# A change to a kernel

A Trainium2 kernel in Tile for eight cores. Each change is traced through the code before it is run; then its result is given, and at the end why.

## The inputs

From the reference program:

~~~python
D_MODEL = 2048
BATCH = 1
SEQ = 512
DEPTH = 1
CHUNK = 64
N_MIXERS = 2
N_RWKV = (DEPTH + N_MIXERS - 1) // N_MIXERS
N_MAMBA = DEPTH // N_MIXERS
RWKV_HEAD = 64
RWKV_HEADS = D_MODEL // RWKV_HEAD
LORA_DECAY = 96
LORA_ICLR = 96
LORA_VALUE = 64
LORA_GATE = 256
GN_EPS = 64e-5
SSM_INNER = 2 * D_MODEL
SSM_HEAD = 64
SSM_HEADS = SSM_INNER // SSM_HEAD
SSM_GROUPS = 8
SSM_HPG = SSM_HEADS // SSM_GROUPS
SSM_STATE = 128
SSM_CONV = 4
SSM_BC = SSM_GROUPS * SSM_STATE
SSM_CONV_DIM = SSM_INNER + 2 * SSM_BC
SSM_PROJ = SSM_INNER + SSM_CONV_DIM + SSM_HEADS
FFN_HIDDEN = 5504
FFN_CONV = 3
RMS_EPS = 1e-6
N_MOD = 6
kernel_name = "rwkv7_mamba2_convffn_sandwich_adaln_trunk"
~~~

The reference program's inputs, by name, type and shape, before any split over the cores:

~~~text
x: bfloat16 [1, 512, 2048]
c: bfloat16 [1, 2048]
ada_w: bfloat16 [2048, 12288]
ada_b: bfloat16 [12288]
ada_table: bfloat16 [1, 12288]
norm_mix_pre: bfloat16 [1, 2048]
norm_mix_post: bfloat16 [1, 2048]
norm_ffn_pre: bfloat16 [1, 2048]
norm_ffn_post: bfloat16 [1, 2048]
rwkv_mu: bfloat16 [1, 6, 2048]
rwkv_w_rkv: bfloat16 [1, 3, 2048, 2048]
rwkv_w0: bfloat16 [1, 2048]
rwkv_w1: bfloat16 [1, 2048, 96]
rwkv_w2: bfloat16 [1, 96, 2048]
rwkv_a0: bfloat16 [1, 2048]
rwkv_a1: bfloat16 [1, 2048, 96]
rwkv_a2: bfloat16 [1, 96, 2048]
rwkv_v0: bfloat16 [0, 2048]
rwkv_v1: bfloat16 [0, 2048, 64]
rwkv_v2: bfloat16 [0, 64, 2048]
rwkv_g1: bfloat16 [1, 2048, 256]
rwkv_g2: bfloat16 [1, 256, 2048]
rwkv_k_k: bfloat16 [1, 2048]
rwkv_k_a: bfloat16 [1, 2048]
rwkv_r_k: bfloat16 [1, 32, 64]
rwkv_ln_w: bfloat16 [1, 2048]
rwkv_ln_b: bfloat16 [1, 2048]
rwkv_w_o: bfloat16 [1, 2048, 2048]
ssm_w_in: bfloat16 [0, 2048, 10304]
ssm_conv_w: bfloat16 [0, 4, 6144]
ssm_conv_b: bfloat16 [0, 6144]
ssm_dt_bias: bfloat16 [0, 64]
ssm_a_log: bfloat16 [0, 64]
ssm_d: bfloat16 [0, 64]
ssm_norm: bfloat16 [0, 4096]
ssm_w_out: bfloat16 [0, 4096, 2048]
ffn_w_in: bfloat16 [1, 2048, 11008]
ffn_conv_w: bfloat16 [1, 3, 11008]
ffn_conv_b: bfloat16 [1, 11008]
ffn_w_out: bfloat16 [1, 5504, 2048]
~~~

## The kernel

This version passes the check below. Parts that the changes do not touch are left out, as marked.

~~~python
from contextlib import ExitStack
import ml_dtypes
import numpy as np
import concourse.bass as bass
from concourse import mybir
F = mybir.dt.float32
BF = mybir.dt.bfloat16
A = mybir.AluOpType
ACT = mybir.ActivationFunctionType
GROUPS = [list(range(8))]
ALL = ("core_a", "core_b", "hbm")
D = 2048
T = 512
EXPM05 = 0.6065306597126334
PSUM = bass.MemoryType.PSUM
# ... lines 16 to 38 left out
def _consts():
    bf = ml_dtypes.bfloat16
    p = np.arange(128)
    ident = np.eye(128, dtype=np.float32)
    same = (p[:, None] // 32) == (p[None, :] // 32)
# ... lines 44 to 46 left out
    ones_bd = ((p[:, None] // 64) == (p[None, :] // 64)).astype(np.float32)
# ... lines 48 to 56 left out
    cf = np.concatenate([low, up, id32, bd32, (p[:, None] // 8 == p[None, :] // 8) / float(D)], 1).astype(np.float32)
    sel = (p[None, :] % 8 == np.arange(8)[:, None]).astype(np.float32)
    return cb, cf, sel.astype(bf)
def kernel(tc, ins, outs):
    nc = tc.nc
    V, S, G, PE = nc.vector, nc.scalar, nc.gpsimd, nc.tensor
    out = outs[0]
    rid = nc.sync.partition_id()
# ... lines 65 to 67 left out
    sel_d = nc.inline_tensor(sel_np, name="cst_s")
    root = ExitStack()
    def pool(name, bufs=1, space=None, stack=root, side="left"):
        if space is None:
            return stack.enter_context(tc.tile_pool(name=name, bufs=bufs, side=side))
        return stack.enter_context(tc.tile_pool(name=name, bufs=bufs, space=space))
    with root:
        cp = pool("cst")
        cb = cp.tile([128, cb_np.shape[1]], BF, name="cb")
        cf = cp.tile([128, cf_np.shape[1]], F, name="cf")
        ident = cb[:, 0:128]
        m_k = cb[:, 128:512]
        ones_bd = cb[:, 512:640]
        mean_bd = cb[:, 640:768]
        id64 = cb[:, 768:832]
        cent_bd = cb[:, 832:960]
        low_bd = cb[:, 960:1088]
        sel_a, sel_b = cb[:, 1088:1144], cb[:, 1144:1200]
# ... lines 86 to 92 stand in the diff
        xr = cp.tile([128, 4, 256], BF, name="xr")
        frow = cp.tile([48, 128], BF, name="frow")
        st2 = cp.tile([128, 32], F, name="st2")
        crow = cp.tile([16, 128], BF, name="crow")
        nc.sync.dma_start(out=crow[:], in_=ins["c"].rearrange("o (k p) -> (o k) p", p=128))
        b20 = cp.tile([128, 4], F, name="b20")
        G.memset(b20[0:32, 3:4], 0.5)
        G.memset(b20[32:64, 3:4], 1.0)
        G.memset(b20[:, 0:1], 6.931471805599453)
        G.memset(b20[:, 1:2], 64e-5)
        G.memset(b20[:, 2:3], 1e-6)
        th = cp.tile([16, 128], F, name="th")
        S.activation(th[:], crow[:], ACT.Tanh, scale=0.5)
        ph = ExitStack()
        px = ExitStack()
        pps = ExitStack()
        pp = pool("prep", stack=pps)
        hp_ = pool("ph", stack=ph)
        xp = pool("px", stack=px, side="right")
        xs = [xp.tile([128, D], BF, name=f"x{tb}") for tb in range(4)]
# ... lines 113 to 122 left out
        ada_v = ins["ada_w"].rearrange("(k p) (j r c) -> r p k j c", p=128, j=6, r=8)
        bt = ins["ada_b"].rearrange("(j r c) -> r j c", j=6, r=8)
        tt_ = ins["ada_table"].rearrange("o (j r c) -> r o j c", j=6, r=8)
# ... lines 126 to 135 left out
        for tb in range(4):
# ... lines 137 to 175 left out
        cT = cp.tile([128, 16], BF, name="cT")
# ... lines 177 to 191 left out
        with tc.collective(replica_groups=GROUPS, shared_outs=[grow[:]], sems=1) as cc:
            inc = cc.remote_dma_broadcast_einops(
                grow[:], srow[:].rearrange("p j c -> p (j c)"), remote_sem=cc.sems[0], repeat="R p f -> S (R p) f")
            cc.wait_inc(cc.sems[0], inc, acquire=[grow[:]])
        for tb in range(4):
# ... lines 197 to 216 left out
        for k in range(16):
            pt = ps_t.tile([128, T], BF, name="pt")
            for tb in range(4):
                PE.transpose(pt[:, tb * 128 : (tb + 1) * 128], xs[tb][:, k * 128 : (k + 1) * 128], ident)
            if k % 8 not in (0, 3, 6):
                S.activation(hT[:, k, 8:520], pt[:], ACT.Identity, scale=g1T[:, 0, k : k + 1], bias=g1T[:, 1, k : k + 1])
            else:
                V.tensor_scalar(hT[:, k, 8:520], pt[:], g1T[:, 0, k : k + 1], g1T[:, 1, k : k + 1], op0=A.mult, op1=A.add)
            (G if k % 4 == 1 else V).tensor_tensor(xx[:, k, :], hT[:, k, 7:519], hT[:, k, 8:520], op=A.subtract)
            if k > 1:
                lora1(k - 2)
        PE.transpose(pst2[:, 128:142], vrow[96:110, :], ident[96:110, 96:110])
        V.tensor_copy(vT[:, 96:110], pst2[:, 128:142])
        w0T, a0T, kkT, kaT, lnw, lnb, rkT = (vT[:, 96 + 2 * i : 98 + 2 * i] for i in range(7))
        omka = cp.tile([128, 2], F, name="omka")
        V.tensor_scalar(omka[:], kaT, -1.0, 1.0, op0=A.mult, op1=A.add)
        S.activation(st2[:, 30:31], st[:, 7:8], ACT.Tanh)
        pa.close()
        lora1(14)
        lora1(15)
        px.close()
        ms = ExitStack()
        ms.enter_context(tc.manual_schedule(engines={mybir.EngineType.PE, mybir.EngineType.Activation, mybir.EngineType.DVE, mybir.EngineType.Pool}))
        S.activation(lab[:, 8:264], plo[:, 0:256], ACT.Copy)
        V.tensor_copy(lab[:, 264:520], plo[:, 256:512])
        ld = pp.tile([128, 2, T], F, name="ld", tag="ld")
        aT = pp.tile([128, 2, T], BF, name="aT")
        gT = pp.tile([128, 2, T], BF, name="gT")
        rT = pp.tile([128, 2, T], BF, name="rT")
        kT = pp.tile([128, 2, T], BF, name="kT")
        vvT = pp.tile([128, 2, T], BF, name="vvT")
        mp = pool("mix", bufs=6, stack=ph)
# ... lines 249 to 254 stand in the diff
        def big(name, dt=BF, p_=None):
            return (p_ or sp1).tile([128, 2, T], dt, name=name)
        kk0, sq = big("kk0"), big("sq")
        rn = sp1.tile([128, 2, T], F, name="rn")
        rnb = big("rnb")
        cs = big("cs", F)
        e1s = sp1.tile([128, 2, 16, 34], BF, name="e1s")
        G.memset(e1s[:, :, :, 0:2], 1.0)
# ... lines 263 to 269 left out
        def premix(j, m):
            pre[j, m] = mq.tile([128, 2, T], BF, name=f"q{j}{m}")
            for i in range(2):
                k = 2 * m + i
                S.activation(pre[j, m][:, i, :], xx[:, k, :], ACT.Copy, scale=muT[:, j, k : k + 1])
                done.add((j, k))
        t1s = {}
        def mix(j, m):
            t1 = pre.pop((j, m), None) or mp.tile([128, 2, T], BF, name="t1")
            for i in range(2):
                k = 2 * m + i
                if j == 1 and i and m > 1:
                    S.activation(t1[:, i, :], xx[:, k, :], ACT.Copy, scale=muT[:, j, k : k + 1])
# ... lines 283 to 285 left out
            (G if pool_ else V).tensor_tensor(t1[:], t1[:], hT[:, 2 * m : 2 * m + 2, 8:520], op=A.add)
            t1s[j, 2 * m], t1s[j, 2 * m + 1] = t1[:, 0, :], t1[:, 1, :]
        mixes = [(j, m) for j in (1, 0, 2) for m in range(8)]
        def ahead(n):
            while n > 0 and mixes:
                mix(*mixes.pop(0))
                n -= 1
        def project(j, dst, side=()):
            pr_ = [ps_r.tile([128, T], F, name=f"prk{c}") for c in range(2)]
            for k in range(16):
                for c in range(2):
                    PE.matmul(pr_[c][:], lhsT=w_rkv[:, j, k, c * 128 : (c + 1) * 128], rhs=t1s[j, k], start=(k == 0), stop=(k == 15))
                if k % 2:
                    ahead(1)
                for f in side[k : k + 1]:
                    f()
            for c in range(2):
                S.activation(dst[:, c, :], pr_[c][:], ACT.Copy)
        def s_zero():
# ... lines 305 to 310 stand in the diff
            S.activation(ld[:, c, :], pz[:], ACT.Sigmoid, bias=w0T[:, c : c + 1])
        def low_a(c):
            pz = ps_k.tile([128, T], F, name="pk")
            PE.matmul(pz[:], lhsT=a2[:, c * 128 : (c + 1) * 128], rhs=lga[:], start=True, stop=True)
            S.activation(aT[:, c, :], pz[:], ACT.Sigmoid, bias=a0T[:, c : c + 1])
        def low_g(c):
            cs_ = slice(c * 128, (c + 1) * 128)
            pz = ps_l.tile([128, T], F, name="pl")
            PE.matmul(pz[:], lhsT=g2[:, 0, cs_], rhs=lgg[:, 0, :], start=True, stop=False)
            PE.matmul(pz[:], lhsT=g2[:, 1, cs_], rhs=lgg[:, 1, :], start=False, stop=True)
            S.activation(gT[:, c, :], pz[:], ACT.Copy)
        def s_kk0():
            for c in range(2):
                V.tensor_scalar(kk0[:, c, :], kT[:, c, :], kkT[:, c : c + 1], None, op0=A.mult)
            S.activation(sq[:], kk0[:], ACT.Square)
        def s_norm():
            for c in range(2):
                pss = ps_k.tile([128, T], F, name="pk")
                PE.matmul(pss[:], lhsT=ones_bd, rhs=sq[:, c, :], start=True, stop=True)
                V.tensor_scalar(rn[:, c, :], pss[:], 1e-24, None, op0=A.max)
        def s_ln():
            S.activation(rnb[:], rn[:], ACT.Abs_reciprocal_sqrt)
        def s_cs(c):
            V.tensor_tensor_scan(cs[:, c, :], seg[:], ld[:, c, :], 0.0, op0=A.mult, op1=A.add)
        def s_exp(c):
            S.activation(e1[:, c], ch(cs[:, c, :]), ACT.Exp, scale=-EXPM05)
            S.activation(e2[:, c, :], cs[:, c, :], ACT.Exp, scale=EXPM05)
        def s_k2():
            for c in range(2):
                V.tensor_scalar(k2[:, c, :], aT[:, c, :], kaT[:, c : c + 1], omka[:, c : c + 1], op0=A.mult, op1=A.add)
# ... lines 341 to 351 left out
        def s_pw(tb):
            ts_ = slice(tb * 128, (tb + 1) * 128)
# ... lines 354 to 363 left out
        def seq(*fs):
            def run():
                for f in fs:
                    f()
# ... lines 368 to 379 left out
        lgw = hp_.tile([96, T], BF, name="lgw")
        lga = hp_.tile([96, T], BF, name="lga")
        lgg = hp_.tile([128, 2, T], BF, name="lgg")
        with tc.collective(replica_groups=GROUPS, shared_outs=[lgw[:], lga[:], lgg[:]], sems=3) as cc:
            inc = cc.remote_dma_broadcast_einops(lgw[:], lsd[44:56, :], remote_sem=cc.sems[0], repeat="R i t -> S (R i) t")
            cc.wait_inc(cc.sems[0], inc, acquire=[lgw[:]])
            inc = cc.remote_dma_broadcast_einops(lga[:], lsd[32:44, :], remote_sem=cc.sems[1], repeat="R i t -> S (R i) t")
            cc.wait_inc(cc.sems[1], inc, acquire=[lga[:]])
            inc = cc.remote_dma_broadcast_einops(lgg[:], lsd[0:32, :], remote_sem=cc.sems[2], repeat="R (h i) t -> S (R i) h t", sizes={"h": 2})
            cc.wait_inc(cc.sems[2], inc, acquire=[lgg[:]])
# ... lines 390 to 402 left out
        sp = pool("scan", stack=scs)
        pc_ = ExitStack()
        ps1 = pool("ps1", bufs=2, space=PSUM, stack=pc_)
        ps2 = pool("ps2", bufs=1, space=PSUM, stack=pc_)
        psl = pool("psl", bufs=5, space=PSUM, stack=pc_)
        pwa = sp.tile([128, 2, 16, 2, 128], BF, name="pwa", tag="pwa")
        pwb = sp.tile([128, 2, 16, 2, 128], BF, name="pwb", tag="pwb")
        pws = [pw0, pwa[:, 0], pwa[:, 1], pwb[:, 0], pwb[:, 1]]
        rh = big("rh", BF, sp)
        qz = sp.tile([128, 2, 2, T], BF, name="qz", tag="qz")
        mbd = sp.tile([128, 16, 2, 128], BF, name="mbd", tag="mbd")
        bp, kp = big("bp"), big("kp")
        rk = big("rk", BF, sp)
        pcs = sp1.tile([128, 2, 16], F, name="pcs")
        pcb = sp1.tile([128, 2, 16], BF, name="pcb")
        dp = sp.tile([128, 16, 2, 64], BF, name="dp", tag="dp")
        x0 = sp.tile([128, 4, 2, 2, 128], BF, name="x0", tag="x0")
        wu = sp.tile([128, 4, 2, 2, 128], BF, name="wu", tag="wu")
        lkr = sp.tile([128, 4, 2, 2, 384], BF, name="lkr", tag="lkr")
        tok = {nm: sp.tile([128, 4, 2, 128], BF, name="tk_" + nm) for nm in ("v", "b", "k")}
        def to_tokens(nm, srct):
# ... lines 424 to 427 left out
            if nm == "a":
                V.tensor_copy(x0[:, :, :, :, 0:64], pt[:].rearrange("p t c (q j) -> p t c q j", q=2))
            else:
                S.activation(tok[nm][:], pt[:], ACT.Copy, scale=-1.0 if nm == "b" else 1.0)
        def scores(tb):
            ts_ = slice(tb * 128, (tb + 1) * 128)
            for c in range(2):
                for par in range(2):
                    pk = ps1.tile([128, 384], F, name="p1")
                    PE.matmul(pk[:, 0:256], lhsT=kh[:, c, ts_], rhs=arz[:, par, c, tb].rearrange("p a i -> p (a i)"), start=True, stop=True)
                    PE.matmul(pk[:, 256:384], lhsT=bh[:, c, ts_], rhs=arz[:, par, c, tb, 1, :], start=True, stop=True)
                    V.tensor_tensor(lkr[:, tb, c, par, :], pk[:], m_k, op=A.mult)
        def lakv(tb):
            pv = ps1.tile([128, 2, 2, 64], F, name="p1")
            for c in range(2):
                for par in range(2):
                    PE.matmul(pv[:, c, par, :], lhsT=lkr[:, tb, c, par, 0:128], rhs=tok["v"][:, tb, c, 64 * par : 64 * par + 64], start=True, stop=True)
            S.activation(x0[:, tb, :, :, 64:128], pv[:], ACT.Copy)
        S.activation(pcs[:], cs[:, :, 31::32], ACT.Exp, scale=-EXPM05)
        V.tensor_copy(pcb[:], pcs[:])
        V.tensor_tensor(kh[:], k2[:], e2[:], op=A.mult)
        for c in range(2):
            V.tensor_tensor(ch(rh[:, c, :]), ch(rT[:, c, :]), e1[:, c], op=A.mult)
        for par in range(2):
            z = slice(64 * par, 64 * par + 64)
            for c in range(2):
                S.activation(arz[z, par, c, :, 1, :], rh[z, c, :].rearrange("p (t i) -> p t i", i=128), ACT.Copy)
        for c in range(2):
            pcbc = pcb[:, c, :].unsqueeze(2).broadcast_to([128, 16, 32])
# ... lines 457 to 462 stand in the diff
            G.memset(mbd[o, :, :, 64 * par : 64 * par + 64], 0.0)
        for c in range(2):
            G.tensor_tensor(
                dp[:, :, c, :], pcb[:, c, :].unsqueeze(2).broadcast_to([128, 16, 64]),
                id64.unsqueeze(1).broadcast_to([128, 16, 64]), op=A.mult)
        def extra(step, tb):
            n = 4 * step + tb
            if n == 0:
                to_tokens("v", vvT)
            elif n == 1:
                to_tokens("a", ah)
            elif 2 <= n < 6:
                scores(n - 2)
                lakv(n - 2)
            elif n == 8:
                to_tokens("b", bp)
            elif n == 9:
                to_tokens("k", kp)
# ... lines 481 to 487 stand in the diff
        def square(step, tb):
            cur = pws[step]
            nx = pws[step + 1]
            for f in range(2) if step < 3 else (1,):
                pn = psl.tile([128, 4, 128], F, name="pn")
                for h in range(4):
                    g = 4 * tb + h
                    PE.matmul(pn[:, h, :], lhsT=cur[:, g, 1 - f, :], rhs=cur[:, g, f, :], start=True, stop=True)
                evac(nx[:, 4 * tb : 4 * tb + 4, f, :], pn[:])
# ... lines 497 to 524 stand in the diff
        G.memset(frow[:], 0.0)
        cw = ins["ffn_conv_w"].rearrange("o t (s r c) -> r o t s c", s=2, r=8)
        cbv = ins["ffn_conv_b"].rearrange("o (s r c) -> r o s c", s=2, r=8)
        for s in range(2):
            for t in range(4):
                src = (cw[bass.ds(rid, 1), 0, t, s, :] if t < 3 else cbv[bass.ds(rid, 1), 0, s, :])
                r0 = (s * 4 + t) * 6
                nc.sync.dma_start(out=frow[r0 : r0 + 5, :], in_=src[:, 0:640].rearrange("o (k p) -> (o k) p", p=128))
                nc.sync.dma_start(out=frow[r0 + 5 : r0 + 6, 0:48], in_=src[:, 640:688])
        def load_w_in(q):
            ks = slice(4 * q, 4 * q + 4)
            for s in range(2):
# ... lines 537 to 559 stand in the diff
        pss_ = pool("pss", bufs=1, space=PSUM, stack=pg)
        ps4 = pool("ps4", bufs=1, space=PSUM, stack=pg)
        pf = ExitStack()
        psm = pool("psm", bufs=1, space=PSUM, stack=pf)
        pMN = psm.tile([128, 4, 2, 2, 2, 64], F, name="pMN")
# ... lines 565 to 575 stand in the diff
                            rs = slice(32 * cc_, 32 * cc_ + 32)
                            z = slice(64 * par, 64 * par + 64)
                            Bt = tok["b"][rs, tb, c, 64 * par : 64 * par + 64]
                            Kt = tok["k"][rs, tb, c, 64 * par : 64 * par + 64]
                            Vt = tok["v"][rs, tb, c, 64 * par : 64 * par + 64]
                            if op == 0:
                                PE.matmul(pMN[z, cc_, v, 0, c], lhsT=wu[rs, tb, c, par, 0:64], rhs=Bt, start=False, stop=False, skip_group_check=True)
                            elif op == 1:
# ... lines 584 to 597 stand in the diff
            ts_ = slice(tb * 128, (tb + 1) * 128)
            for par in range(2):
                z = slice(64 * par, 64 * par + 64)
# ... lines 601 to 695 stand in the diff
        yc2 = sp.tile([128, 2, T], BF, name="yc2", tag="x0")
        rsb = sp.tile([128, 2, T], BF, name="rsb", tag="wu")
        ybf = big("ybf", BF, sp)
        gn = ExitStack()
        gn.enter_context(tc.manual_schedule(engines={mybir.EngineType.PE, mybir.EngineType.Activation, mybir.EngineType.DVE}))
        S.activation(yb[:, 0, :], yps[0][:], ACT.Copy)
        V.tensor_copy(yb[:, 1, :], yps[1][:])
        pms = []
        for c in range(2):
            pm = ps5.tile([128, T], F, name="p5")
            PE.matmul(pm[:], lhsT=cent_bd, rhs=yb[:, c, :], start=True, stop=True)
            S.activation(yc2[:, c, :], pm[:], ACT.Square)
            V.tensor_copy(ybf[:, c, :], pm[:])
        for c in range(2):
            pm = ps5.tile([128, T], F, name="p5")
            PE.matmul(pm[:], lhsT=mean_bd, rhs=yc2[:, c, :], start=True, stop=True)
            S.activation(rsb[:, c, :], pm[:], ACT.Abs_reciprocal_sqrt, bias=b20[:, 1:2])
        for c in range(2):
            V.tensor_tensor(ybf[:, c, :], ybf[:, c, :], gT[:, c, :], op=A.mult)
        for c in range(2):
            V.tensor_tensor(yb[:, c, :], ybf[:, c, :], rsb[:, c, :], op=A.mult)
            V.tensor_tensor(yb[:, c, :], yb[:, c, :], rk[:, c, :], op=A.add)
        gn.close()
        pg.close()
        part = sp.tile([128, 4, D], BF, name="part", tag="pwb")
        rc = sp.tile([128, 4, 8, 256], BF, name="rc", tag="pwa")
        pho = ExitStack()
        pso = pool("pso", bufs=4, space=PSUM, stack=pho)
        psq = pool("psq", bufs=1, space=PSUM, stack=pho)
        uu = sp.tile([128, 4, 256], F, name="uu", tag="wu")
        junk2 = cp.tile([128, 256], BF, name="junk2")
# ... lines 727 to 751 left out
        def pair_h2(p):
            for tb in (2 * p, 2 * p + 1):
                V.scalar_tensor_tensor(xn2[:, tb, :], uu[:, tb, :], st2[:, 12 + tb : 13 + tb], gmb[:, 1, :], op0=A.mult, op1=A.add)
            for tb in (2 * p, 2 * p + 1):
                ph2 = psq.tile([128, 2, 128], BF, name=f"ph2{tb % 2}", tag=f"pacc{tb % 2}")
                for g in range(2):
                    PE.transpose(ph2[:, g, :], xn2[:, tb, 128 * g : 128 * g + 128], ident)
                dst = h2s[:, tb].rearrange("p (h g) q -> p g h q", g=2)
                src = ph2[:].rearrange("p g (q h) -> p g h q", h=8)
                if tb % 2:
                    S.activation(dst, src, ACT.Copy)
                else:
                    V.tensor_copy(dst, src)
        with tc.collective(replica_groups=GROUPS, shared_outs=[rc[:], h2a[:]], sems=8) as cc:
            def project_o(tb):
                for n in range(4):
                    po = pso.tile([128, 512], F, name="po")
                    for c in range(2):
                        PE.matmul(po[:], lhsT=piece(yb[:, c, :], tb), rhs=w_o[:, c, n * 512 : (n + 1) * 512], start=(c == 0), stop=(c == 1))
                    if n % 2:
                        S.activation(part[:, tb, n * 512 : (n + 1) * 512], po[:], ACT.Copy)
                    else:
                        V.tensor_copy(part[:, tb, n * 512 : (n + 1) * 512], po[:])
                inc = cc.remote_dma_broadcast_einops(
                    rc[:, tb], part[:, tb, :], remote_sem=cc.sems[tb],
                    rearrange="R (S p) (h c) -> S (p h) R c", sizes={"h": 8, "S": 8})
                cc.wait_inc(cc.sems[tb], inc, acquire=[rc[:, tb]])
            def send_h2(f):
                inc = cc.remote_dma_broadcast_einops(
                    h2a[:, f].rearrange("p r k t -> p r (k t)"), h2s[:, f].rearrange("p k t -> p (k t)"), remote_sem=cc.sems[4 + f], repeat="R p f -> S p R f")
                cc.wait_inc(cc.sems[4 + f], inc, acquire=[h2a[:, f]])
            with tc.manual_schedule():
# ... lines 784 to 790 stand in the diff
                pair_stat(0, 0)
                pair_res(0)
                acc_rows(2)
                pair_stat(0, 1)
                acc_rows(3)
                pair_h2(0)
                pair_stat(1, 0)
# ... lines 798 to 804 left out
        pho.close()
        V.tensor_copy(w_out[0:1, :, 0:1], h2a[0:1, 3, 7, 0:6, 0:1])
        nc.sync.dma_start(out=w_out[:, 0:5, :], in_=ins["ffn_w_out"][0, 0:640, :].rearrange("(k p) n -> p k n", p=128))
        nc.sync.dma_start(out=w_out[0:48, 5, :], in_=ins["ffn_w_out"][0, 640:688, :])
        ffs = ExitStack()
        fp = pool("ffn", bufs=2, stack=ffs)
        cvs = [pp.tile([128, 2, T], F, name="cv0", tag="ld"), sp.tile([128, 2, T], F, name="cv1", tag="x0")]
        tgs = sp.tile([128, 2, T], F, name="tg", tag="dp")
        pfi = ExitStack()
        psu = pool("psu", bufs=3, space=PSUM, stack=pfi)
        psv = pool("psv", bufs=4, space=PSUM, stack=pfi)
        psp = pool("psp", space=PSUM, stack=pfi)
        hid = sp.tile([128, 6, T], BF, name="hid", tag="mbd")
        def conv(ps, n, s, j):
            u = fp.tile([128, 528], BF, name=f"u{s}")
            G.memset(u[0:n, 0:16], 0.0)
            S.activation(u[0:n, 16:528], ps, ACT.Copy)
            o = cvs[s][:, j % 2]
            w = [fT[0:n, (s * 4 + t) * 6 + j : (s * 4 + t) * 6 + j + 1] for t in range(4)]
            V.tensor_scalar(o[0:n, :], u[0:n, 16:528], w[2], w[3], op0=A.mult, op1=A.add)
            V.scalar_tensor_tensor(o[0:n, :], u[0:n, 15:527], w[1], o[0:n, :], op0=A.mult, op1=A.add)
            V.scalar_tensor_tensor(o[0:n, :], u[0:n, 14:526], w[0], o[0:n, :], op0=A.mult, op1=A.add)
            return o
        for j in (0, 5, 1, 2, 3, 4):
# ... lines 829 to 833 left out
            pus = [psu.tile([128, T], F, name="pu") for _ in cols]
            for f in range(2) if j == 0 else (None,):
                for pu, (o, m) in zip(pus, cols):
                    for k in range(16):
                        dst, rhs = pu[0:m, :], h2a[:, :, :, k, :]
                        if f is not None:
                            dst, rhs = pu[0:m, 256 * f : 256 * f + 256], h2a[:, 2 * f : 2 * f + 2, :, k, :]
                        PE.matmul(
                            dst.rearrange("p (b r q) -> p b r q", r=8, q=16), lhsT=w_in[:, k, o : o + m], rhs=rhs,
                            start=(k == 0), stop=(k == 15), skip_group_check=True)
            gsrc = pus[0][0:n, :]
            vsrc = pus[1][0:n, :] if j < 5 else pus[0][64:112, :]
            cg = conv(gsrc, n, 0, j)
            cv = conv(vsrc, n, 1, j)
# ... lines 848 to 854 stand in the diff
        pr4 = psp.tile([128, 4], F, name="pr4")
        ov = out.rearrange("o (b r q) (h c) -> o b (q h) r c", b=4, r=8, h=8)
        def ffn_out(tb, mid=None, then=None):
            pvs = [psv.tile([128, 512], F, name="pv") for _ in range(4)]
            def mm(j, nq):
                n = 128 if j < 5 else 48
                PE.matmul(pvs[nq][:], lhsT=piece(hid[0:n, j, :], tb), rhs=w_out[0:n, j, nq * 512 : (nq + 1) * 512], start=(j == 0), stop=(j == 4))
            def evac_part(nq):
                if nq % 2:
                    S.activation(part[:, tb, nq * 512 : (nq + 1) * 512], pvs[nq][:], ACT.Copy)
                else:
                    V.tensor_copy(part[:, tb, nq * 512 : (nq + 1) * 512], pvs[nq][:])
# ... lines 867 to 870 left out
                        mm(j, nq)
            for nq in range(4):
                if tb > 0:
                    for j in order:
                        mm(j, nq)
                if nq == 0 and mid is not None:
                    rows_b(mid)
# ... lines 878 to 903 stand in the diff
        with tc.manual_schedule(engines={mybir.EngineType.PE, mybir.EngineType.Activation, mybir.EngineType.DVE}):
            ffn_out(0)
            S.activation(st2[:, 31:32], hid[:, 4, 0:1], ACT.Abs_reciprocal_sqrt, scale=0.0, bias=b20[:, 1:2])
            send([0], [])
            ffn_out(1)
            rows_a(0)
            ffn_out(2, 0, lambda: send([1], [0]))
# ... lines 911 to 918 left out
        pfi.close()
        ffs.close()
        scs.close()
        pps.close()
~~~

## The check

Each version is built for the chip and then run in the instruction-level simulator with its race detector on. The run must end, and the outputs must be finite and agree with the reference within bounds. A version can fail by a data race, a semaphore race, a deadlock, NaN or inf, wrong values, a read of memory that it has not written, or a refusal by the build. The simulator fills memory that was never written with NaN and refuses most reads of bytes that still belong to an earlier tile. Tile gives a tile its slot at its first write; tiles of one tag take their slots in the order in which the code first writes them, while other ready work may be reordered; a deadlock over slots is found when the kernel is built.

## Change 1, to the kernel above

~~~diff
--- before.py
+++ after.py
@@ -86,7 +86,7 @@
         low, up, id32 = cf[:, 0:32], cf[:, 32:64], cf[:, 64:96]
         bd32 = cf[:, 96:224]
         pairm = cf[:, 224:352]
-        seg = cp.tile([128, T], F, name="seg")
+        seg = cp.tile([128, T], BF, name="seg")
         G.memset(seg[:], 1.0)
         G.memset(seg[:, 0::32], 0.0)
         sel = cp.tile([8, 128], BF, name="sel")
@@ -249,6 +249,14 @@
         mq = pool("mixq", bufs=1, stack=ph)
         ps_r = pool("ps_r", bufs=2, space=PSUM, stack=pb)
         ps_k = pool("ps_k", bufs=2, space=PSUM, stack=pb)
+        elp = pool("early", side="right")
+        zz = elp.tile([128, 8, D], BF, name="zz")
+        zf = zz[:].rearrange("p a n -> p (a n)").rearrange("p (h k j c) -> p h k j c", h=2, k=16, j=2)
+        ats = [zf[:, 0], zf[:, 1]]
+        w_o, w_out = zz[:, 0:2, :], zz[:, 2:8, :]
+        adab2 = elp.tile([1, 4, 256], BF, name="adab2")
+        adat2 = elp.tile([1, 4, 256], BF, name="adat2")
+        nrow2 = elp.tile([1, 3, 256], BF, name="nrow2")
         scs1 = ExitStack()
         sp1 = pool("scan1", stack=scs1, side="right")
         arz = sp1.tile([128, 2, 2, 4, 2, 128], BF, name="arz")
@@ -305,6 +313,16 @@
             for par in range(2):
                 o = slice(64 * (1 - par), 64 * (1 - par) + 64)
                 G.memset(arz[o, par], 0.0)
+            for hf in range(2):
+                G.tensor_copy(ats[hf][0:1, 0:16:4, :, 0:1], lgw[0:1, 0:8].rearrange("p (k j c) -> p k j c", k=4, j=2))
+            nc.sync.dma_start(out=adab2[:], in_=bt[bass.ds(rid, 1), 2:6, :])
+            nc.sync.dma_start(out=adat2[:], in_=tt_[bass.ds(rid, 1), :, 2:6, :].squeeze(0))
+            for i, n in enumerate(["norm_mix_post", "norm_ffn_pre", "norm_ffn_post"]):
+                nc.sync.dma_start(out=nrow2[:, i, :], in_=ins[n][:, :])
+            for hf in range(2):
+                for q in range(4):
+                    for j in range(2):
+                        nc.sync.dma_start(out=ats[hf][:, 4 * q : 4 * q + 4, j, :], in_=ada_v[bass.ds(rid, 1), :, 4 * q : 4 * q + 4, 2 + 2 * hf + j, :].squeeze(0))
         def low_w(c):
             pz = ps_l.tile([128, T], F, name="pl")
             PE.matmul(pz[:], lhsT=w2[:, c * 128 : (c + 1) * 128], rhs=lgw[:], start=True, stop=True)
@@ -457,6 +475,8 @@
             for d_, s_ in ((bp, bh), (kp, kh)):
                 G.tensor_tensor(d_[:, c, :].rearrange("p (n i) -> p n i", i=32), s_[:, c, :].rearrange("p (n i) -> p n i", i=32), pcbc, op=A.mult)
         G.tensor_tensor(rk[:], rT[:], k2[:], op=A.mult)
+        for c in range(2):
+            G.tensor_scalar(rk[:, c, :], rk[:, c, :], rkT[:, c : c + 1], None, op0=A.mult)
         for par in range(2):
             o = slice(64 * (1 - par), 64 * (1 - par) + 64)
             G.memset(qz[o, par], 0.0)
@@ -481,7 +501,7 @@
         nev = [0]
         def evac(dst, src):
             nev[0] += 1
-            if nev[0] % 7:
+            if nev[0] % 5:
                 S.activation(dst, src, ACT.Copy)
             else:
                 V.tensor_copy(dst, src)
@@ -497,28 +517,69 @@
         def apply(step, tb):
             src, dst = (x0, wu) if step % 2 == 0 else (wu, x0)
             px_ = psl.tile([128, 4, 128], F, name="pn")
+            on_act = step > 1 and tb % 2 == 1
+            if on_act:
+                PE.matmul(px_[:], lhsT=ident, rhs=src[:, tb].rearrange("p c q x -> p (c q) x"), start=True, stop=False, skip_group_check=True)
             for h in range(4):
-                PE.matmul(px_[:, h, :], lhsT=pws[step][:, 4 * tb + h, 1, :], rhs=src[:, tb, h // 2, h % 2, :], start=True, stop=True)
-            V.tensor_tensor(dst[:, tb].rearrange("p c q x -> p (c q) x"), px_[:], src[:, tb].rearrange("p c q x -> p (c q) x"), op=A.add)
+                PE.matmul(px_[:, h, :], lhsT=pws[step][:, 4 * tb + h, 1, :], rhs=src[:, tb, h // 2, h % 2, :], start=not on_act, stop=True, skip_group_check=on_act)
+            if on_act:
+                S.activation(dst[:, tb].rearrange("p c q x -> p (c q) x"), px_[:], ACT.Copy)
+            else:
+                V.tensor_tensor(dst[:, tb].rearrange("p c q x -> p (c q) x"), px_[:], src[:, tb].rearrange("p c q x -> p (c q) x"), op=A.add)
+        gst = {}
+        badd2 = pp.tile([1, 4, 256], F, name="badd2", tag="ld")
+        grow2 = cp.tile([8, 1024], F, name="grow2")
+        grow2b = cp.tile([8, 1024], BF, name="grow2b")
+        def late_gemv(k0, n):
+            for i in range(k0, min(k0 + n, 32)):
+                hf, k = i // 16, i % 16
+                if k == 0:
+                    gst["ps"] = ps2.tile([1, 512], F, name="g2ps", tag="p2")
+                PE.matmul(gst["ps"][:], lhsT=cT[:, k : k + 1], rhs=ats[hf][:, k, :, :].rearrange("p j c -> p (j c)"), start=(k == 0), stop=(k == 15))
+                if k == 15:
+                    sl = slice(2 * hf, 2 * hf + 2)
+                    G.tensor_tensor(badd2[:, sl, :], adab2[:, sl, :], adat2[:, sl, :], op=A.add)
+                    V.tensor_tensor(badd2[:, sl, :], gst["ps"][:].rearrange("p (j c) -> p j c", j=2), badd2[:, sl, :], op=A.add)
+        def late_post():
+            V.scalar_tensor_tensor(badd2[:, 2, :], badd2[:, 2, :], 1.0, nrow2[:, 1, :], op0=A.add, op1=A.mult)
+            G.tensor_tensor(badd2[:, 0, :], badd2[:, 0, :], nrow2[:, 0, :], op=A.mult)
+            G.tensor_tensor(badd2[:, 3, :], badd2[:, 3, :], nrow2[:, 2, :], op=A.mult)
+            with tc.collective(replica_groups=GROUPS, shared_outs=[grow2[:]], sems=1) as cc:
+                inc = cc.remote_dma_broadcast_einops(
+                    grow2[:], badd2[:].rearrange("p j c -> p (j c)"), remote_sem=cc.sems[0], repeat="R p f -> S (R p) f")
+                cc.wait_inc(cc.sems[0], inc, acquire=[grow2[:]])
+            G.tensor_copy(grow2b[:], grow2[:])
+        def bonus(c):
+            pm = ps2.tile([128, T], F, name="pbon", tag="p2")
+            PE.matmul(pm[:], lhsT=ones_bd, rhs=rk[:, c, :], start=True, stop=True)
+            S.activation(rk[:, c, :], pm[:], ACT.Copy)
+            G.tensor_tensor(rk[:, c, :], rk[:, c, :], vvT[:, c, :], op=A.mult)
+            G.tensor_scalar(rk[:, c, :], rk[:, c, :], lnb[:, c : c + 1], None, op0=A.add)
+            G.tensor_tensor(rk[:, c, :], rk[:, c, :], gT[:, c, :], op=A.mult)
+            G.tensor_scalar(gT[:, c, :], gT[:, c, :], lnw[:, c : c + 1], None, op0=A.mult)
         for step in range(4):
             for tb in range(4):
                 square(step, tb)
                 extra(step, tb)
                 if step > 1:
                     apply(step - 2, tb)
+                late_gemv(8 * step + 2 * tb, 2)
+        late_post()
+        nc.sync.dma_start(out=w_o, in_=ins["rwkv_w_o"][0].rearrange("(k p) n -> p k n", p=128))
+        nc.sync.dma_start(out=sel[:], in_=sel_d[:])
+        bonus(0)
+        bonus(1)
+        scs1.close()
+        ms = ExitStack()
+        ms.enter_context(tc.manual_schedule(engines={mybir.EngineType.PE, mybir.EngineType.Activation, mybir.EngineType.DVE}))
         for step in range(2, 5):
             for tb in range(4):
                 apply(step, tb)
-        scs1.close()
         pc_.close()
         wip = pool("w_in", side="right")
-        w_o = wip.tile([128, 2, D], BF, name="w_o")
-        w_out = wip.tile([128, 6, D], BF, name="w_out")
         w_in = wip.tile([128, 16, 1392], BF, name="w_in")
         G.memset(w_in[:, :, 1328:1344], 0.0)
         wiv = ins["ffn_w_in"][0].rearrange("(k p) (s r c) -> r p k s c", p=128, s=2, r=8)
-        nc.sync.dma_start(out=w_o[:], in_=ins["rwkv_w_o"][0].rearrange("(k p) n -> p k n", p=128))
-        nc.sync.dma_start(out=sel[:], in_=sel_d[:])
         xrv = ins["x"].rearrange("o (b r q) (h c) -> r o b (q h) c", b=4, r=8, h=8)
         for b in range(4):
             nc.sync.dma_start(out=xr[:, b, :], in_=xrv[bass.ds(rid, 1), 0, b].squeeze(0))
@@ -537,23 +598,7 @@
                 src = wiv[bass.ds(rid, 1), :, ks, s, :].squeeze(0)
                 nc.sync.dma_start(out=w_in[:, ks, 640 * s : 640 * s + 640], in_=src[:, :, 0:640])
                 nc.sync.dma_start(out=w_in[:, ks, 1280 + 64 * s : 1328 + 64 * s], in_=src[:, :, 640:688])
-        load_w_in(0)
-        adab2 = pp.tile([1, 4, 256], BF, name="adab2", tag="kT")
-        adat2 = pp.tile([1, 4, 256], BF, name="adat2", tag="rT")
-        nrow2 = pp.tile([1, 3, 256], BF, name="nrow2", tag="aT")
-        badd2 = pp.tile([1, 4, 256], F, name="badd2", tag="ld")
-        srow2 = sp.tile([1, 4, 256], F, name="srow2", tag="x0")
-        ats = [sp.tile([128, 16, 2, 256], BF, name=f"at{h}", tag=("pwa", "pwb")[h]) for h in range(2)]
-        nc.sync.dma_start(out=adab2[:], in_=bt[bass.ds(rid, 1), 2:6, :])
-        nc.sync.dma_start(out=adat2[:], in_=tt_[bass.ds(rid, 1), :, 2:6, :].squeeze(0))
-        for i, n in enumerate(["norm_mix_post", "norm_ffn_pre", "norm_ffn_post"]):
-            nc.sync.dma_start(out=nrow2[:, i, :], in_=ins[n][:, :])
-        grow2 = cp.tile([8, 1024], F, name="grow2")
-        for hf in range(2):
-            for q in range(4):
-                for j in range(2):
-                    nc.sync.dma_start(out=ats[hf][:, 4 * q : 4 * q + 4, j, :], in_=ada_v[bass.ds(rid, 1), :, 4 * q : 4 * q + 4, 2 + 2 * hf + j, :].squeeze(0))
-        for q in range(1, 4):
+        for q in range(4):
             load_w_in(q)
         pg = ExitStack()
         psy = pool("psy", bufs=1, space=PSUM, stack=pg)
@@ -565,11 +610,12 @@
         nt = sp.tile([128, 4, 4, 2, 64], BF, name="nt", tag="nt")
         def chunk_maps(tb):
             v = tb % 2
-            for cc_ in range(4):
-                for par in range(2):
-                    z = slice(64 * par, 64 * par + 64)
-                    PE.matmul(pMN[z, cc_, v, 0], lhsT=ident[z, z], rhs=dp[z, 4 * tb + cc_, :, :], start=True, stop=False, skip_group_check=True)
-            for c in range(2):
+            def diag():
+                for cc_ in range(4):
+                    for par in range(2):
+                        z = slice(64 * par, 64 * par + 64)
+                        PE.matmul(pMN[z, cc_, v, 0], lhsT=ident[z, z], rhs=dp[z, 4 * tb + cc_, :, :], start=True, stop=False, skip_group_check=True)
+            def outer(c):
                 for op in range(3):
                     for par in range(2):
                         for cc_ in range(4):
@@ -584,14 +630,16 @@
                                 PE.matmul(pMN[z, cc_, v, 1, c], lhsT=Bt, rhs=wu[rs, tb, c, par, 64:128], start=False, stop=False, skip_group_check=True)
                             else:
                                 PE.matmul(pMN[z, cc_, v, 1, c], lhsT=Kt, rhs=Vt, start=False, stop=(c == 1), skip_group_check=True)
-            for par in range(2):
-                z = slice(64 * par, 64 * par + 64)
-                dst = mbd[z, 4 * tb : 4 * tb + 4, :, 64 * par : 64 * par + 64]
-                if par:
-                    S.activation(dst, pMN[z, :, v, 0], ACT.Copy)
-                else:
-                    V.tensor_copy(dst, pMN[z, :, v, 0])
-            S.activation(nt[:, tb], pMN[:, :, v, 1], ACT.Copy)
+            def evac_maps():
+                for par in range(2):
+                    z = slice(64 * par, 64 * par + 64)
+                    dst = mbd[z, 4 * tb : 4 * tb + 4, :, 64 * par : 64 * par + 64]
+                    if par or tb:
+                        S.activation(dst, pMN[z, :, v, 0], ACT.Copy)
+                    else:
+                        V.tensor_copy(dst, pMN[z, :, v, 0])
+                S.activation(nt[:, tb], pMN[:, :, v, 1], ACT.Copy)
+            return [(0.43, diag), (0.3, lambda: outer(0)), (0.3, lambda: (outer(1), evac_maps()))]
         yps = [psy.tile([128, T], F, name=f"y{c}") for c in range(2)]
         sal = sp.tile([128, 16, 2, 64], BF, name="sal", tag="dp")
         def y_local(c, tb):
@@ -601,95 +649,72 @@
                 PE.matmul(yps[c][z, ts_], lhsT=wu[:, tb, c, par, 64:128], rhs=lkr[:, tb, c, par, 256:384], start=(tb == 0), stop=False, skip_group_check=True)
                 PE.matmul(yps[c][z, ts_], lhsT=tok["v"][:, tb, c, 64 * par : 64 * par + 64], rhs=lkr[:, tb, c, par, 128:256], start=False, stop=False, skip_group_check=True)
         def q_map(c):
-            pq = ps4.tile([128, T], F, name="p3")
-            for par in range(2):
-                z = slice(64 * par, 64 * par + 64)
-                PE.matmul(pq[z, :], lhsT=ident[z, z], rhs=rh[z, c, :], start=True, stop=False, skip_group_check=True)
-            for tb in range(4):
-                ts_ = slice(tb * 128, (tb + 1) * 128)
+            def first():
+                pq = ps4.tile([128, T], F, name="p3", tag="p3")
+                qst[c] = pq
                 for par in range(2):
                     z = slice(64 * par, 64 * par + 64)
-                    PE.matmul(pq[z, ts_], lhsT=wu[:, tb, c, par, 0:64], rhs=lkr[:, tb, c, par, 256:384], start=False, stop=(tb == 3), skip_group_check=True)
-            for par in range(2):
-                z = slice(64 * par, 64 * par + 64)
-                S.activation(qz[z, par, c, :], pq[z, :], ACT.Copy)
-        def bonus(c):
-            pm = ps4.tile([128, T], F, name="p3")
-            PE.matmul(pm[:], lhsT=ones_bd, rhs=rk[:, c, :], start=True, stop=True)
-            V.tensor_tensor(rk[:, c, :], pm[:], vvT[:, c, :], op=A.mult)
-            V.tensor_scalar(rk[:, c, :], rk[:, c, :], lnb[:, c : c + 1], None, op0=A.add)
-            V.tensor_tensor(rk[:, c, :], rk[:, c, :], gT[:, c, :], op=A.mult)
-            V.tensor_scalar(gT[:, c, :], gT[:, c, :], lnw[:, c : c + 1], None, op0=A.mult)
+                    PE.matmul(pq[z, :], lhsT=ident[z, z], rhs=rh[z, c, :], start=True, stop=False, skip_group_check=True)
+            def second():
+                pq = qst[c]
+                for tb in range(4):
+                    ts_ = slice(tb * 128, (tb + 1) * 128)
+                    for par in range(2):
+                        z = slice(64 * par, 64 * par + 64)
+                        PE.matmul(pq[z, ts_], lhsT=wu[:, tb, c, par, 0:64], rhs=lkr[:, tb, c, par, 256:384], start=False, stop=(tb == 3), skip_group_check=True)
+                for par in range(2):
+                    z = slice(64 * par, 64 * par + 64)
+                    S.activation(qz[z, par, c, :], pq[z, :], ACT.Copy)
+            return [(0.43, first), (0.43, second)]
+        qst = {}
         def y_state(ci):
             us = slice(ci * 32, ci * 32 + 32)
             for c in range(2):
                 for par in range(2):
                     PE.matmul(yps[c][64 * par : 64 * par + 64, us], lhsT=sal[:, ci, c, :], rhs=qz[:, par, c, us], start=False, stop=(ci == 15), skip_group_check=True)
-        gst = {}
-        def late_gemv(k0, n):
-            for i in range(k0, min(k0 + n, 32)):
-                hf, k = i // 16, i % 16
-                if k == 0:
-                    gst["ps"] = ps4.tile([1, 512], F, name="g2ps", tag="p3")
-                PE.matmul(gst["ps"][:], lhsT=cT[:, k : k + 1], rhs=ats[hf][:, k, :, :].rearrange("p j c -> p (j c)"), start=(k == 0), stop=(k == 15))
-                if k == 15:
-                    sl = slice(2 * hf, 2 * hf + 2)
-                    G.tensor_tensor(badd2[:, sl, :], adab2[:, sl, :], adat2[:, sl, :], op=A.add)
-                    V.tensor_tensor(badd2[:, sl, :], gst["ps"][:].rearrange("p (j c) -> p j c", j=2), badd2[:, sl, :], op=A.add)
-        def late_post():
-            G.tensor_tensor(srow2[:, 0, :], badd2[:, 0, :], nrow2[:, 0, :], op=A.mult)
-            G.tensor_copy(srow2[:, 1, :], badd2[:, 1, :])
-            G.tensor_tensor(srow2[:, 2, :], badd2[:, 2, :], nrow2[:, 1, :], op=A.mult)
-            G.tensor_tensor(srow2[:, 2, :], srow2[:, 2, :], nrow2[:, 1, :], op=A.add)
-            G.tensor_tensor(srow2[:, 3, :], badd2[:, 3, :], nrow2[:, 2, :], op=A.mult)
-            with tc.collective(replica_groups=GROUPS, shared_outs=[grow2[:]], sems=1) as cc:
-                inc = cc.remote_dma_broadcast_einops(
-                    grow2[:], srow2[:].rearrange("p j c -> p (j c)"), remote_sem=cc.sems[0], repeat="R p f -> S (R p) f")
-                cc.wait_inc(cc.sems[0], inc, acquire=[grow2[:]])
-        grow2b = cp.tile([8, 1024], BF, name="grow2b")
         gmb = cp.tile([128, 4, 256], BF, name="gmb")
         fT = cp.tile([128, 48], F, name="fT")
-        def late_rows(ps):
-            V.tensor_copy(grow2b[:], grow2[:])
-            for i in range(2):
-                po = ps.tile([128, 512], F, name="pacc0", tag="pacc0")
+        def late_row(i):
+            def run():
+                po = ps4.tile([128, 512], F, name=f"ro{i}", tag="p3")
                 PE.matmul(po[:], lhsT=sel[:], rhs=grow2b[:, 512 * i : 512 * i + 512], start=True, stop=True)
                 S.activation(gmb[:, 2 * i : 2 * i + 2, :], po[:].rearrange("p (a c) -> p a c", a=2), ACT.Copy)
-            pf_ = ps.tile([128, 48], BF, name="pacc1", tag="pacc1")
+            return [(0.43, run)]
+        def late_cols():
+            pf_ = ps4.tile([128, 48], BF, name="ro2", tag="p3")
             PE.transpose(pf_[:], frow[:], ident[0:48, 0:48])
-            V.tensor_copy(fT[:], pf_[:])
-        for c in range(2):
-            V.tensor_scalar(rk[:, c, :], rk[:, c, :], rkT[:, c : c + 1], None, op0=A.mult)
-        chunk_maps(0)
-        bonus(0)
-        chunk_maps(1)
-        bonus(1)
+            S.activation(fT[:], pf_[:], ACT.Copy)
+            S.activation(st2[64:128, 31:32], qz[64:128, 1, 1, 511:512], ACT.Abs_reciprocal_sqrt, scale=0.0, bias=b20[64:128, 1:2])
+        def yl(c, tb):
+            return [(0.22, lambda: y_local(c, tb))]
+        for _, f in chunk_maps(0):
+            f()
+        todo = (chunk_maps(1) + yl(0, 0) + yl(1, 0) + chunk_maps(2) + q_map(0) + chunk_maps(3) + q_map(1)
+                + yl(0, 1) + yl(1, 1) + yl(0, 2) + yl(1, 2) + yl(0, 3) + yl(1, 3) + late_row(0) + late_row(1) + [(0.1, late_cols)])
+        nxt = [1]
         for ci in range(16):
             tb, cc_ = ci // 4, ci % 4
             if ci == 0:
                 V.tensor_copy(sal[:, 1], nt[:, 0, 0])
             elif ci < 15:
-                pS = pss_.tile([128, 2, 64], F, name="pS")
+                pS = pss_.tile([128, 2, 64], F, name="pS", tag="pS")
                 for c in range(2):
                     PE.matmul(pS[:, c, :], lhsT=mbd[:, ci, c, :], rhs=sal[:, ci, c, :], start=True, stop=True)
                 V.tensor_tensor(sal[:, ci + 1], pS[:], nt[:, tb, cc_], op=A.add)
-            if ci in (2, 4):
-                chunk_maps(2 if ci == 2 else 3)
-            if ci in (2, 3, 4, 5):
-                late_gemv(4 * (ci - 2), 4)
-            if 5 < ci < 14:
-                late_gemv(16 + 2 * (ci - 6), 2)
-            if ci == 13:
-                late_post()
-                q_map(0)
-                q_map(1)
-                S.activation(st2[64:128, 31:32], qz[64:128, 1, 1, 511:512], ACT.Abs_reciprocal_sqrt, scale=0.0, bias=b20[64:128, 1:2])
-            if 4 <= ci < 12:
-                y_local((ci - 4) // 4, (ci - 4) % 4)
-            if ci >= 14:
-                for k in range(7 * (ci - 14) + 1, 7 * (ci - 14) + 8):
-                    y_state(k)
+            budget = 0.5 if ci else 1.0
+            while todo and budget > 0:
+                cost, f = todo.pop(0)
+                f()
+                budget -= cost
+            if not todo:
+                for _ in range(3 if ci < 14 else 15):
+                    if nxt[0] <= min(ci, 14):
+                        y_state(nxt[0])
+                        nxt[0] += 1
+        for k in range(nxt[0], 15):
+            y_state(k)
         y_state(15)
+        ms.close()
         pf.close()
         ps5 = pool("ps5", bufs=4, space=PSUM, stack=pg)
         yb = big("yb", BF, sp)
@@ -784,7 +809,6 @@
                 project_o(0)
                 project_o(1)
                 project_o(2)
-                late_rows(psq)
                 acc_rows(0)
                 project_o(3)
                 acc_rows(1)
@@ -848,7 +872,8 @@
             tg = tgs[:, j % 2]
             S.activation(tg[0:n, :], cg[0:n, :], ACT.Silu)
             V.tensor_tensor(hid[0:n, j, :], tg[0:n, :], cv[0:n, :], op=A.mult)
-        fr = [fp.tile([128, 256], BF, name=f"fr{i}", bufs=1) for i in range(4)]
+        fr_ = pp.tile([128, 4, 256], BF, name="fr", tag="aT")
+        fr = [fr_[:, i] for i in range(4)]
         fin = sp.tile([128, 4, 8, 256], BF, name="fin", tag="pwa")
         xo_ = sp.tile([128, 4, 256], BF, name="xo", tag="nt")
         xo = [xo_[:, i] for i in range(4)]
@@ -878,26 +903,26 @@
                     then()
                 evac_part(nq)
         def send(sc, gs):
-            outs_ = [fr[t][:] for t in sc] + [fin[:, t] for t in gs]
+            outs_ = [fr[t] for t in sc] + [fin[:, t] for t in gs]
             with tc.collective(replica_groups=GROUPS, shared_outs=outs_, shared_ins=[part[:, t, :] for t in sc], sems=len(outs_)) as cc:
                 inc = {}
                 for i, t in enumerate(sc):
                     inc[i] = cc.remote_dma_broadcast_einops(
-                        fr[t][:], part[:, t, :], remote_sem=cc.sems[i],
+                        fr[t], part[:, t, :], remote_sem=cc.sems[i],
                         reduce="R (S p) (h c) -> S (p h) c", sizes={"h": 8, "S": 8}, op=A.add)
                 for i, t in enumerate(gs):
                     i += len(sc)
                     inc[i] = cc.remote_dma_broadcast_einops(fin[:, t], xo[t], remote_sem=cc.sems[i], repeat="R p f -> S p R f")
                 for i, t in enumerate(sc):
-                    cc.wait_inc(cc.sems[i], inc[i], acquire=[fr[t][:]], acquire_for_writing=[part[:, t, :]])
+                    cc.wait_inc(cc.sems[i], inc[i], acquire=[fr[t]], acquire_for_writing=[part[:, t, :]])
                 for i, t in enumerate(gs):
                     i += len(sc)
                     cc.wait_inc(cc.sems[i], inc[i], acquire=[fin[:, t]])
             for t in gs:
                 nc.sync.dma_start(out=ov[0, t], in_=fin[:, t])
         def rows_a(tb):
-            S.activation(junk2[:], fr[tb][:], ACT.Square, accum_out=st2[:, 16 + tb : 17 + tb])
-            V.tensor_tensor(uu[:, tb, :], fr[tb][:], gmb[:, 3, :], op=A.mult)
+            S.activation(junk2[:], fr[tb], ACT.Square, accum_out=st2[:, 16 + tb : 17 + tb])
+            V.tensor_tensor(uu[:, tb, :], fr[tb], gmb[:, 3, :], op=A.mult)
         def rows_b(tb):
             rstd(st2[:, 20 + tb : 21 + tb], st2[:, 16 + tb : 17 + tb], pr4[:, tb : tb + 1])
             V.scalar_tensor_tensor(xo[tb], uu[:, tb, :], st2[:, 20 + tb : 21 + tb], x1[:, tb, :], op0=A.mult, op1=A.add)
~~~

### Trace

1. The hunks, in order.
 - `seg` becomes BF.
 - A new right-side pool `early` holds `zz` [128, 8, 2048] BF (32 KiB per partition), viewed as `ats`, `w_o` and `w_out`, plus `adab2`, `adat2` and `nrow2`.
 - `s_zero` gains two small Pool copies into `ats` and the ada loads.
 - `rk` is scaled by `rkT` on Pool, earlier than before.
 - `evac` goes to DVE every 5th time rather than every 7th.
 - `apply` may add `src` through an identity matmul. `late_gemv`, `late_post` and `bonus` move into the squaring phase on `ps2` tag "p2". `scs1.close()` moves up, and a new `manual_schedule` over PE, Activation and DVE opens before the last applies.
 - The late loads of `ats` and of the rows leave; `load_w_in` runs in one loop.
 - `chunk_maps` and `q_map` become lists of pieces; `late_row` and `late_cols` use `ps4` tag "p3"; the state loop draws pieces from `todo` by budget; `ms.close()` follows `y_state(15)`.
 - `late_rows(psq)` goes; `fr` becomes slices of one `pp` tile with tag "aT".

2. `seg` holds 1.0 and 0.0, both exact in bf16, and is a plain tensor input of `V.tensor_tensor_scan`. VectorE converts inputs to fp32 internally, so the decay sums do not change.

3. View of `zz`: 8 * 2048 = 16384 = 2 * 16 * 2 * 256, so `zf` is exact. `ats[0]` covers rows 0 to 3 and `ats[1]` rows 4 to 7. `w_o` is rows 0 and 1, so it overlaps `ats[0]`. Its load follows every `late_gemv` in the code, so it waits for the reads of the bytes that it overlaps. The Pool copy has destination `[0:1, 0:16:4, :, 0:1]`, shape [1, 4, 2, 1], and source `lgw[0:1, 0:8]` as [1, 4, 2, 1]. The loads then cover k in fours, both j and both halves: all 32 slices are written before any gemv.

4. `late_gemv(8 * step + 2 * tb, 2)`: step 0 tb 0 gives k 0 and 1; step 1 tb 3 gives 14 and 15, closing half 0; step 3 tb 3 gives 30 and 31, closing half 1. Could the open "p2" accumulation block `extra`? The allocation lines of `to_tokens` are left out. The gemv needs only `cT` and `ats`, so it can finish without the token work. No cycle is visible.

5. `late_post`: `V.scalar_tensor_tensor(badd2[:, 2, :], badd2[:, 2, :], 1.0, nrow2[:, 1, :], ...)` gives (b + 1) * n, equal to the old product plus n. Rows 0 and 3 are multiplied in place and row 1 stays. `grow2b` is copied from `grow2` after the wait. The sums match.

6. `apply` on Activation: the identity matmul with `start=True` writes all 512 columns of the bank, and four `start=False` matmuls each add 128 of them. The Trainium skill states that a matmul without `first_mm` adds where the bit is set, and the bits are set for all 512 columns. The result is src + P src, as in the DVE branch.

7. `bonus`: Activation evacuates PSUM to `rk`, then Pool works only on SBUF tiles. No Pool operand lies in PSUM. `rk` was already scaled by `rkT`, and the old scaling is removed, so it happens once.

8. Does the early `scs1.close()` take away something still read? The later applies use steps 2 to 4, thus `pwa[:, 1]`, `pwb[:, 0]` and `pwb[:, 1]`, all in `sp`, with `x0` and `wu` also in `sp`. The last printed users of `bp`, `kp` and `pcb` come before it. It closes.

9. The budget loop by hand. ci 0, budget 1.0: 0.43 + 0.3 + 0.3, so `chunk_maps(1)` completes. ci 1: two `yl`, then diag of tb 2. ci 2: both outers of tb 2. ci 3: `q_map(0)`. ci 4: diag and outer(0) of tb 3. ci 5: outer(1) of tb 3 and `q_map(1)` first. ci 9: `late_row(1)` and `late_cols`; `todo` is empty. The maps for tb 1, 2 and 3 are ready before ci 4, 8 and 12. `y_state` runs 1-3, 4-6, 7-9, 10-12, 13, 14 at ci 9 to 14, then 15. The values are consistent.

10. Which slot does `sal` take? `sal = sp.tile([128, 16, 2, 64], BF, name="sal", tag="dp")` and `dp = sp.tile([128, 16, 2, 64], BF, name="dp", tag="dp")`, with `sp = pool("scan", stack=scs)` and `bufs=1`: one slot. `sal` gets it at its first write, `V.tensor_copy(sal[:, 1], nt[:, 0, 0])` at ci 0, which must wait for the release of `dp`, after all its readers.

11. The last reader of `dp` is the diag of `chunk_maps(3)`: `rhs=dp[z, 4 * tb + cc_, :, :]` with tb 3, popped at ci 4. The diags of tb 1 and tb 2 also come after the ci 0 copy in the code. On PE at ci 1, ahead of diags 2 and 3, stands `PE.matmul(pS[:, c, :], lhsT=mbd[:, ci, c, :], rhs=sal[:, ci, c, :], ...)`, which reads `sal[:, 1]`.

12. Can PE pull the diags ahead? The old code also had `chunk_maps(2)` at ci 2, after the first `sal` write, but the diff adds `manual_schedule` at this place. There the scheduler was apparently free to move those ready diags before the state matmuls. The new `ms` covers PE, Activation and DVE and closes only after `y_state(15)`, so PE keeps the code's order. The close of the earlier `ms` is in lines left out; the new entry would be pointless were it still open.

13. The cycle: the DVE copy into `sal` waits for `dp`'s slot; the slot waits for diag 3 on PE; diag 3 is queued behind the ci 1 matmul; that matmul waits for the DVE copy. It exists on every schedule that the manual order permits.

14. The remaining places. The `ps4` "p3" tiles (`q_map`, rows, cols) are each evacuated before the next is written. `pMN` halves alternate only after the previous tb's matmuls are complete in PE order. `fr` as slices of tag "aT" is [4, 256] BF, 2 KiB, the size of `aT`, whose last printed read is in `s_k2`. The space total of the right side with `early` beside `sp1` cannot be formed from the printed lines.

15. Weighing. Arithmetic, views and PSUM flags hold. The one certain fault is the shared "dp" slot under a fixed engine order, which needs `dp` dead before `sal` is born while the loop reads `dp` until ci 4. A space refusal is only possible. The forecast is a deadlock over a slot, found while the kernel is built.

Verdict before the run: it deadlocks (chance of passing: 5 in 100).

### Result

The version deadlocked.

~~~text
concourse.bass_interp.DeadlockException: Deadlock detected!
Tile u0_2210 (needed by I-2211, InstMemset from kernel.py::844) is waiting for a slot of tag 'u0' (without tag= or offset=, a tile's tag is its name) of pool 'ffn' (bufs=2); all of that tag's slots are held by u0_2131, u0_2162.
Tile u1_2216 (needed by I-2217, InstMemset from kernel.py::844) is waiting for a slot of tag 'u1' (without tag= or offset=, a tile's tag is its name) of pool 'ffn' (bufs=2); all of that tag's slots are held by u1_2137, u1_2168.
Tile h2a_1873 (needed by I-1875, InstRemoteDMABroadcastHostgenTriggerAnt from kernel.py::790) is waiting for a slot of tag 'lkr' of pool 'scan' (bufs=1); all of that tag's slots are held by lkr_821.
Tile sal_1398 (needed by I-1460, InstTensorCopy from kernel.py::698) is waiting for a slot of tag 'dp' of pool 'scan' (bufs=1); all of that tag's slots are held by dp_818.
If the tiles on a line above must be live at the same time, raise bufs= for their tag or give some of them another tag.
Core 0, ins I-1521, InstMatmult from kernel.py::702 deadlocked waiting for instruction I-1460, InstTensorCopy from kernel.py::698 to complete in instruction I-1521
Core 0, ins I-1522, InstMatmult from kernel.py::702 deadlocked waiting for instruction I-1460, InstTensorCopy from kernel.py::698 to complete in instruction I-1522
Core 0, ins I-1522, InstMatmult from kernel.py::702 deadlocked waiting for instruction I-1521, InstMatmult from kernel.py::702 to start in instruction I-1522
Core 0, ins I-1523, InstTensorTensor from kernel.py::703 deadlocked waiting for instruction I-1522, InstMatmult from kernel.py::702 to complete in instruction I-1523
Core 0, ins I-1523, InstTensorTensor from kernel.py::703 deadlocked waiting for instruction I-1521, InstMatmult from kernel.py::702 to complete in instruction I-1523
Core 0, ins I-1523, InstTensorTensor from kernel.py::703 deadlocked waiting for instruction I-1460, InstTensorCopy from kernel.py::698 to start in instruction I-1523
[cut]
~~~

## Trying a fix

Steps 10 to 13 already found this: sal_1398 waits for tag 'dp', held by dp_818; the matmuls I-1521 and I-1522 wait for the copy I-1460. The repair tried here gives `sal` a slot that is dead before the state loop: "pwa", last read by `apply(2, tb)`.

~~~diff
--- before.py
+++ after.py
@@ -642,5 +642,5 @@
             return [(0.43, diag), (0.3, lambda: outer(0)), (0.3, lambda: (outer(1), evac_maps()))]
         yps = [psy.tile([128, T], F, name=f"y{c}") for c in range(2)]
-        sal = sp.tile([128, 16, 2, 64], BF, name="sal", tag="dp")
+        sal = sp.tile([128, 16, 2, 64], BF, name="sal", tag="pwa")
         def y_local(c, tb):
             ts_ = slice(tb * 128, (tb + 1) * 128)
~~~

Every printed reader of `pwa` precedes the first write of `sal`, and `rc` is first written after `y_state(15)`, so the wait points backwards. The slot holds 16 KiB per partition and `sal` needs 4 KiB, so no space is added. The lines for u0, h2a and u1 look like followers. A second fault, such as a race or a wrong value in the moved gemv, bonus or rows, may have been hidden; the printed arithmetic holds, so a pass is likelier. Chance of passing: 80 in 100.

The patched version passed the check.

The run confirms that with `sal` out of tag "dp" the build ends and the outputs agree; the patched version was not run on a chip. The patch cures the fault for the check. It gives up little: `sal` now holds the "pwa" slot until `y_state(15)`, so `rc` cannot take it earlier, though its data depend on those results anyway. The code shows no other place to mend. The moved gemv, bonus and rows passed only together, so none is proven alone.

## Why change 1 failed

The deciding rule is printed in the check: a tile gets its slot at its first write, and tiles of one tag are first written in code order. With one slot, every reader of the earlier tile must be able to finish before that write.

The kernel before the change shares the same tag, with `chunk_maps(2)` and `chunk_maps(3)` after the first `sal` write. What likely protected it is that no printed manual order covers that loop, so ready diags could move ahead.

On a chip. The build stops while the instructions are being ordered, so no program exists and nothing reaches a chip.

The trace in hindsight. The forecast was right. Steps 10 to 13 decided it, and the pass of the patched version, which moves `sal` alone to another tag, bears them out. The budget of step 9 recounts correctly: diag 2 at ci 1, diag 3 at ci 4, `todo` empty at ci 9. Step 12 rested partly on left-out lines, the close of the earlier `ms`, and on a guess that the old scheduler moved the diags; the results agree but do not print either. The space doubt of step 14 is settled by the pass of the patched version.

To carry over. When a change puts a `manual_schedule` around a loop, check each tile first written inside it that must take a slot from an earlier tile: no access of the earlier tile may wait, through its data or through a fixed engine order, for the first write of the new tile.
